# A change to a kernel

A Trainium2 kernel in raw Bass. Each change is traced through the code before it is run; then its result is given, and at the end why.

## The inputs

From the reference program:

~~~python
D_MODEL = 1024
BATCH = 1
SEQ = 256
DEPTH = 2
DEC_BATCH = 8
DEC_SEQ = 8
PAST_LEN = 2048
PAGE_SIZE = 128
N_MEM = 256
D_A = 512
K_A = 31
D_B = 1024
K_B = 4
H_B = 8
BW_B = D_B // H_B
LRU_C = 8.0
D_C = 512
H_C = 4
DH_C = D_C // H_C
N_BRANCH = 3
D_IN = 2 * D_A + 2 * D_B + D_C + N_BRANCH * D_MODEL
SPLITS = (2 * D_A, 2 * D_A + D_B, 2 * D_A + 2 * D_B, 2 * D_A + 2 * D_B + D_C)
D_FF = 2816
N_EXPERTS = 8
TOP_K = 2
D_FF_E = 2816
N_DENSE = (DEPTH + 1) // 2
N_MOE = DEPTH // 2
ALPHA = (2.0 * DEPTH) ** 0.25
BETA = (8.0 * DEPTH) ** -0.25
LN_EPS = 1e-5
kernel_name = 'hybrid_conv_rglru_memxattn_decoder_step'
~~~

The reference program's inputs, by name, type and shape:

~~~text
x_prompt: float32 [1, 256, 1024]
x_sample: float32 [8, 8, 1024]
state_conv_a: float32 [2, 8, 30, 512]
state_conv_b: float32 [2, 8, 3, 1024]
state_rglru: float32 [2, 8, 1024]
cache_mem_k: float32 [2, 8, 256, 4, 128]
cache_mem_v: float32 [2, 8, 256, 4, 128]
mem_prompt: float32 [1, 256, 1024]
w_in: float32 [2, 1024, 6656]
b_in: float32 [2, 6656]
w_conv_a: float32 [2, 31, 512]
b_conv_a: float32 [2, 512]
ln_a_g: float32 [2, 512]
ln_a_b: float32 [2, 512]
w_a_out: float32 [2, 512, 1024]
w_conv_b: float32 [2, 4, 1024]
b_conv_b: float32 [2, 1024]
w_rg_a: float32 [2, 8, 128, 128]
b_rg_a: float32 [2, 1024]
w_rg_x: float32 [2, 8, 128, 128]
b_rg_x: float32 [2, 1024]
lru_lambda: float32 [2, 1024]
w_b_out: float32 [2, 1024, 1024]
w_mem_kv: float32 [2, 1024, 1024]
w_c_out: float32 [2, 512, 1024]
w_mix_out: float32 [2, 1024, 1024]
ln1_g: float32 [2, 1024]
ln1_b: float32 [2, 1024]
w_ff_gate: float32 [1, 1024, 2816]
w_ff_up: float32 [1, 1024, 2816]
w_ff_down: float32 [1, 2816, 1024]
w_router: float32 [1, 1024, 8]
b_router: float32 [1, 8]
w_e_gate: float32 [1, 8, 1024, 2816]
w_e_up: float32 [1, 8, 1024, 2816]
w_e_down: float32 [1, 8, 2816, 1024]
ln2_g: float32 [2, 1024]
ln2_b: float32 [2, 1024]
~~~

## The kernel

This version passes the check below. Parts that the changes do not touch are left out, as marked.

~~~python
from contextlib import ExitStack
import concourse.bass as bass
from concourse import mybir
F32 = mybir.dt.float32
F32R = mybir.dt.float32r
I32 = mybir.dt.int32
U32 = mybir.dt.uint32
ALU = mybir.AluOpType
ACT = mybir.ActivationFunctionType
AX = mybir.AxisListType
P = 128
DEPTH = 2
D = 1024
KT = D // P
SEQ, DEC, DSEQ = 256, 8, 8
NSAMP = DEC * DSEQ
T = SEQ + NSAMP
TOK = [0, 128, T - 128]
DUP = 64
N_MEM = 256
D_A, K_A = 512, 31
D_B, K_B = 1024, 4
D_C, H_C = 512, 4
JA, JB, JC = D_A // P, D_B // P, D_C // P
D_IN = 2 * D_A + 2 * D_B + D_C + 3 * D
D_FF = 2816
FT = D_FF // P
NE = 8
CAP = T // 2
CAP_B = CAP - P
NO_ROW = 4096
ALPHA = (2.0 * DEPTH) ** 0.25
EPS = 1e-5
QSCALE = float(P) ** -0.5
LN_STEPS = len(TOK)
HIST = 1 + JB + 2 + JA
SLOTS = 6
E_SLOTS = 11
SPLITS = 3
AHEAD = 2
UNIT = 1024
SBUF_FIRST, SBUF_END = 16512, 229344
BANKS = 8
TURN = (2, 0, 1)
MEAN_AFTER = 2
TAIL, HEAD = T, T + NSAMP
LAST = 3
SCORES = [0, 1, 2, 3, 8, 4, 5, 6, 7, 9]
BRANCHES = [(2, "yc"), (0, "ya"), (1, "yb")]
SEG_A = K_A - 1 + DSEQ
SEG_B = K_B - 1 + DSEQ
LEN_A = K_A - 1 + SEQ + DEC * SEG_A
LEN_B = K_B - 1 + SEQ + DEC * SEG_B
_c = 0
COL = {}
# ... lines 56 to 60 left out
NCOL = _c
PAIR = 2 * UNIT
CHUNKS = [[2 * j, 2 * j + 1] for j in range(5)] + [[FT // 2 - 1]]
NJ = len(CHUNKS)
POSITIONS = []
# ... lines 66 to 69 left out
NPOS = len(POSITIONS)
HI_A, HI_B, LO_B, LO_A = slice(0, P), slice(P, CAP), slice(CAP, CAP + CAP_B), slice(CAP + CAP_B, 2 * CAP)
BOTH_B, HI = slice(P, CAP + CAP_B), slice(0, CAP)
AT = {_key: _n for _n, _key in enumerate(POSITIONS)}
MID = 3 * len(CHUNKS[0])
SLOT_OF = [1, 2, 3, 4] + (NJ - 2) * [0, 1, 2, 3, 4, 5] + [1, 2, 3, 0, 5]
RING_ROW = {_s: _n for _n, _s in enumerate(dict.fromkeys(SLOT_OF))}
E_RING = 6
SPLIT_AHEAD, LOAD_AHEAD = 5, 10
BANK_G, BANK_U, BANK_T, BANK_X, BANK_D, BANK_DB = 0, 1, 2, 3, 4, 6
XT_TILES = [(BANK_G, 0, 3), (BANK_X, 3, 3), (BANK_U, 6, 2)]
def unit_at(n):
    kind, f = POSITIONS[n]
    return {"gate": 4 * f, "up": 4 * f + 2, "down": 2 * FT + 2 * f}[kind]
def before_in_slot(m):
    q = m - 1
    while SLOT_OF[q % NPOS] != SLOT_OF[m % NPOS]:
        q -= 1
    return q
def fills_of(slot, n=NPOS):
    return sum(s == slot for s in SLOT_OF[:n])
assert len(SLOT_OF) == NPOS
assert all(m - before_in_slot(m) >= SPLIT_AHEAD for m in range(NPOS))
ZA_U, ZA_G, ZB, ZG, ZQ, ZM = 0, JA, 2 * JA, 2 * JA + JB, 2 * JA + 2 * JB, 2 * JA + 2 * JB + JC
class Tile:
    def __init__(self, bank, use):
        self.bank, self.use, self.done = bank, use, None
class Plan:
    def __init__(self):
        self.steps = 0
        self.tiles = {}
        self.next_bank = 0
        self.uses = [0] * BANKS
        self.unit_done = []
        self.unit_of = {}
        self.split = {}
    def tile(self, *key, bank=None):
        if bank is None:
            bank = self.next_bank
            self.next_bank = (bank + 1) % BANKS
        self.tiles[key] = Tile(bank, self.uses[bank])
        self.uses[bank] += 1
    def step(self, closes=(), unit=None, split=False):
        self.steps += 1
        for key in closes:
            if key not in self.tiles:
                self.tile(*key)
            self.tiles[key].done = self.steps
        if unit is not None:
            self.unit_of[unit] = len(self.unit_done)
            if split:
                self.split[len(self.unit_done)] = len(self.split)
            self.unit_done.append(self.steps)
    def rows(self, l, name, n_units):
        for n in range(6):
            self.tile(l, name, n)
        for k in range(n_units - LAST):
            self.step((), (l, name, k), split=True)
        for t in TURN:
            if t == TURN[-1]:
                for k in range(n_units - LAST, n_units - 1):
                    self.step((), (l, name, k), split=True)
            self.step([(l, name, 2 * t), (l, name, 2 * t + 1)],
                      (l, name, n_units - 1) if t == TURN[-1] else None, split=t == TURN[-1])
    def raw_unit(self, *key):
        self.unit_of[key] = len(self.unit_done)
        self.unit_done.append(self.steps)
def make_plan():
    p = Plan()
    for l in range(DEPTH):
# ... lines 140 to 147 left out
        for m in range(2):
            p.tile(l, "v", m)
# ... lines 150 to 152 left out
        for n in range(2):
            p.tile(l, "ss", n, bank=turns_of[n])
        for b in range(DEC):
            p.tile(l, "zb", b, bank=turns_of[2 + 2 * (b % 3)])
            p.tile(l, "ps", b, bank=turns_of[3 + 2 * (b % 3)])
# ... lines 158 to 165 left out
        for h in range(H_C):
            p.tile(l, "o", h)
        others = [(p.next_bank + n) % BANKS for n in range(4)]
        p.tile(l, "mean", 0, bank=others[0])
        for n in range(KT):
            p.tile(l, "g", 2, n, bank=others[(n + 1) % 4])
        p.tile(l, "var", 0, bank=others[(KT + 1) % 4])
# ... lines 173 to 206 left out
def trunk(nc, x0, x0T, chan, rows, hist, stream, router_w, router_b, experts,
# ... lines 208 to 211 left out
    with ExitStack() as ctx:
        sbuf_at = [SBUF_FIRST]
        def place(name, shape, at, dt=F32):
            return nc.alloc_sbuf_tensor_at(name, shape, dt, offset=at)
        def sb(name, shape, dt=F32):
            n = 4
            for d in shape[1:]:
                n *= d
            at = sbuf_at[0]
            sbuf_at[0] += (n + 31) // 32 * 32
            assert sbuf_at[0] <= SBUF_END, name
            return place(name, shape, at, dt)
        def sem(name):
            return ctx.enter_context(nc.semaphore(name))
        psum = ctx.enter_context(nc.psum_tensor("psum", [P, BANKS, 512], F32))
# ... lines 227 to 259 left out
        x_rows = nc.dram_tensor("x_rows", [T, D], F32, kind="Internal").ap()
        out_acc = nc.dram_tensor("out_acc", [T, D], F32, kind="Internal").ap()
        ARENA = 28248
# ... lines 263 to 265 left out
        def cut(n, a=None):
            at = off[0]
            off[0] += n
            assert off[0] <= ARENA
            v = arena[:, at:at + n]
            return v.rearrange("p (a b) -> p a b", a=a) if a else v
        def cut_r(name, n, a):
            v = place(name, [P, a, n // a], arena_at + 4 * off[0], F32R)
            off[0] += n
            assert off[0] <= ARENA
            return v
        def share(n, *names):
            at = arena_at + 4 * off[0]
            return [cut(n)] + [place(name, [P, a, c], at, F32R) for name, a, c in names]
        def blocks_of(v, a, n):
            return v[:, 0:a * n].rearrange("p (a b) -> p a b", a=a)
# ... lines 282 to 333 left out
        sg_b = cut(512)
        ys_b = arena[:, off[0] - 1024:off[0]]
        h_b = cut(512)
        rows_a = cut(D)
        off[0] = 2 * E_RING * PAIR
        wr = cut(KT * NE, KT)
        brow = cut(NE)
        lgT = cut(T)
        lg = cut(3 * NE, 3)
        top = cut(3 * 8, 3)
        topf = cut(3 * 2, 3)
        gate2 = cut(3 * 2, 3)
        den = cut(3)
        m1 = cut(3 * NE, 3)
        m2 = cut(3 * NE, 3)
        hit = cut(3 * NE, 3)
        count = cut(NE)
        nmax = cut(2)
        rows_b = lnp[:, 0, :]
        zero = place("zero", [P, 512], lnp_at + 4 * (D + 3 * CAP), F32R)
        pick = lnp[:, 1, 0:3 * CAP].rearrange("p (t c) -> p t c", t=3)
        xe = place("xe", [P, KT, 2 * CAP], xth_at, F32R)
        hT = place("hT", [P, 2, 4, 2 * CAP], xtl_at, F32R)
        xT = place("xT", [P, KT, T], xtl_at)
        e_ring = place("e_ring", [P, E_RING, 2, UNIT], ring_at)
        eps_c = sb("eps_c", [P, 1])
        stats = sb("stats", [P, 3, 2, 6])
        mv = sb("mv", [P, 3, 4])
        lamw = sb("lamw", [P, 6, DEPTH, JB])
        topi = sb("topi", [P, 3, 8], U32)
        slot_full = [sem(f"slot_full{s}") for s in range(SLOTS)]
        e_full = [sem(f"e_full{s}") for s in range(E_RING)]
        hi_e, lo_e, mm_e = sem("hi_e"), sem("lo_e"), sem("mm_e")
        sig_done, gated_done, hid_done = sem("sig_done"), sem("gated_done"), sem("hid_done")
        ht_done, hth_done, htl_done = sem("ht_done"), sem("hth_done"), sem("htl_done")
        xt_done, xeh_done, xel_done = sem("xt_done"), sem("xeh_done"), sem("xel_done")
        idx_mm, idx_done, rows_landed = sem("idx_mm"), sem("idx_done"), sem("rows_landed")
        out_moved, ys_done, turn_done, scur_done = (sem("out_moved"), sem("ys_done"), sem("turn_done"),
                                                    sem("scur_done"))
        acc_back = [sem(f"acc_back{t}") for t in range(3)]
        x_scaled, acc_in, gate_cur, ys_sum = sem("x_scaled"), sem("acc_in"), sem("gate_cur"), sem("ys_sum")
        hb_ready, hb_sum = sem("hb_ready"), sem("hb_sum")
        fetch_begun, scatter_begun = sem("fetch_begun"), sem("scatter_begun")
        xc_ready = sem("xc_ready")
        mm_done = sem("mm_done")
        evac = [sem(f"evac{b}") for b in range(BANKS)]
        x_in, par_in = sem("x_in"), sem("par_in")
        xt_in = [sem("xt_in0"), sem("xt_in1")]
        memh_ready, meml_ready = sem("memh_ready"), sem("meml_ready")
        xtl_ready, xn_ready = sem("xtl_ready"), sem("xn_ready")
        oh_ready = sem("oh_ready")
        sah_ready, sal_ready = sem("sah_ready"), sem("sal_ready")
        hgh_ready, hgl_ready = sem("hgh_ready"), sem("hgl_ready")
        lo_moved = sem("lo_moved")
        mgh_ready, mgl_ready = sem("mgh_ready"), sem("mgl_ready")
        ln_in = sem("ln_in")
        hi_done, lo_done = sem("hi_done"), sem("lo_done")
        xth_ready = sem("xth_ready")
        dhh_ready, dhl_ready = sem("dhh_ready"), sem("dhl_ready")
        hist_in, hist_small_in = sem("hist_in"), sem("hist_small_in")
        router_in = sem("router_in")
        kv_out, tail_a_out, tail_b_out, h_out, y_out = (sem("kv_out"), sem("tail_a_out"), sem("tail_b_out"),
                                                        sem("h_out"), sem("y_out"))
        const_step, const_ready = sem("const_step"), sem("const_ready")
        hist_ready = sem("hist_ready")
        tails_ready = sem("tails_ready")
        htail_ready = sem("htail_ready")
        dve_step = sem("dve_step")
        dve_placed, act_placed = sem("dve_placed"), sem("act_placed")
        spl_exp, spl_ready = sem("spl_exp"), sem("spl_ready")
        spl_ask = sem("spl_ask")
        eps_ready, bn_done, sa_lin, mg_part = sem("eps_ready"), sem("bn_done"), sem("sa_lin"), sem("mg_part")
        lg_zero, pos_read = sem("lg_zero"), sem("pos_read")
        glu_done = sem("glu_done")
        conv_b_done = sem("conv_b_done")
        conv_a_tap = sem("conv_a_tap")
        negmax = sem("negmax")
        probs = sem("probs")
        dev_ready = sem("dev_ready")
# ... lines 413 to 423 left out
        def tile_of(*key):
            return plan.tiles[key]
        def bank(*key):
            return psum[:, plan.tiles[key].bank, :]
        mem_units = [plan.unit_of[l, "mem", n] for l in range(DEPTH) for n in range(2)]
        def filled(eng, *key):
            eng.wait_ge(mm_done, plan.tiles[key].done)
        def emptied(eng, *key):
            t = plan.tiles[key]
            eng.wait_ge(evac[t.bank], t.use + 1)
        def frees(ins, *key):
            ins.then_inc(evac[plan.tiles[key].bank], 1)
        def take(eng, *key):
            t = plan.tiles[key]
            if t.use:
                eng.wait_ge(evac[t.bank], t.use)
        def weights(eng, *key):
            u = plan.unit_of[key]
            slot_wait(eng, u)
            return ring[:, u % SLOTS, :]
        def slot_wait(eng, u):
            eng.wait_ge(slot_full[u % SLOTS], 16 * (u // SLOTS + 1))
        def parts(eng, *key):
            q = plan.split[plan.unit_of[key]]
            eng.wait_ge(lo_done, q + 1)
            return wh[:, q % SPLITS, :], wl[:, q % SPLITS, :]
        split_steps = [plan.unit_done[u] for u in plan.split]
        def make_hi(act, u):
            q = plan.split[u]
            slot_wait(act, u)
            if q >= SPLITS:
                act.wait_ge(mm_done, split_steps[q - SPLITS])
            act.copy(wh[:, q % SPLITS, :], ring[:, u % SLOTS, :]).then_inc(hi_done, 1)
        def make_lo(dve, u):
            q = plan.split[u]
            dve.wait_ge(hi_done, q + 1)
            dve.tensor_tensor(wl[:, q % SPLITS, :], ring[:, u % SLOTS, :], wh[:, q % SPLITS, :].bitcast(F32),
                               ALU.subtract).then_inc(lo_done, 1)
        def last_rows(l, name, n_units):
            return plan.unit_done[plan.unit_of[l, name, n_units - LAST]]
        def near(u, step):
            return (plan.split[u] < sum(done <= step for done in split_steps) + AHEAD and
                    u < sum(done <= step for done in plan.unit_done) + 2 * AHEAD)
        def samp(v):
            return v.rearrange("p (b t) -> p b t", b=DEC)
        def seg_a(j, k, n):
            return ua[:, j, K_A - 1 + SEQ:LEN_A].rearrange("p (b s) -> p b s", b=DEC)[:, :, k:k + n]
        def seg_b(j, k, n):
            return zb[:, j, K_B - 1 + SEQ:LEN_B].rearrange("p (b s) -> p b s", b=DEC)[:, :, k:k + n]
        def col(l, name, n=0, w=1):
            c = COL[name] + n
            return par[:, l, c:c + w]
        def ring_place(m):
            r = RING_ROW[SLOT_OF[m % NPOS]]
            return e_ring[:, (n_units + 2 * r) % SLOTS // 2 if r < SLOTS // 2 else r]
        def e_landed(eng, m, i=0):
            r, wrap = SLOT_OF[m % NPOS], m // NPOS
            eng.wait_ge(e_full[r], i * (16 * fills_of(r)) + 16 * (wrap * fills_of(r) + fills_of(r, m % NPOS) + 1))
        def expert_hi(act, m, i=0):
            e_landed(act, m, i)
            if before_in_slot(m) >= 0 or m >= SPLIT_AHEAD:
                act.wait_ge(mm_e, i * NPOS + max(before_in_slot(m) + 1, 1))
            act.copy(wph[:, SLOT_OF[m % NPOS], :], ring_place(m).rearrange("p u c -> p (u c)")).then_inc(hi_e, 1)
        def expert_lo(dve, m, i=0):
            dve.wait_ge(hi_e, i * NPOS + (m + 1))
            s = SLOT_OF[m % NPOS]
            dve.tensor_tensor(wpl[:, s, :], ring_place(m).rearrange("p u c -> p (u c)"), wph[:, s, :].bitcast(F32),
                              ALU.subtract).then_inc(lo_e, 1)
        def used(eng, kind, f, i):
            eng.wait_ge(mm_e, i * NPOS + (AT[kind, f] + 1))
        def turns(eng, turn):
            eng.wait_ge(nv_ready, 1)
            nv = eng.value_load(nvi[0:1, 0:1], min_val=NE, max_val=2 * NE)
            with eng.Fori(0, nv) as i:
                n = eng.value_load(size[0:1, bass.ds(i, 1)], min_val=0, max_val=1)
                with eng.If(n > 0):
                    turn(i, True)
                with eng.Else():
                    turn(i, False)
            return nv
        def layer_norm_std(act, n, l=None, name=None, ahead=None):
            act.wait_ge(eps_ready, 1)
            act.activation(turn_top[0:1], ones[0:1, 0:1], ACT.Sqrt)
            if name:
                for c in range(2):
                    filled(act, l, name, 4 + c)
                    act.copy(lo_rows[DUP:P, 512 * c:512 * c + 512], bank(l, name, 4 + c)[0:DUP])\
                       .then_inc(lo_moved, 1)
            for m, t in enumerate(TURN):
# ... lines 513 to 523 left out
        def _(sp):
# ... lines 525 to 535 left out
            def load(m, e, i=0):
                first = e * (3 * FT) + unit_at(m % NPOS)
                sp.dma_start(ring_place(m), experts[bass.ds(first, 2)].rearrange("u p c -> p u c"))\
                  .then_inc(e_full[SLOT_OF[m % NPOS]], 16)
# ... lines 540 to 549 left out
            def expert(i, e, last):
                for m in range(LOAD_AHEAD, last):
                    sp.wait_ge(lo_e, i * NPOS + (before_in_slot(m) + 1))
                    load(m, e + 1 if m >= NPOS else e)
            def free_after(i):
                for m in range(NPOS, NPOS + SPLIT_AHEAD):
                    sp.wait_ge(lo_e, i * NPOS + before_in_slot(m) + 1)
                    sp.sem_inc(e_full[SLOT_OF[m % NPOS]], 16)
            with sp.Fori(0, NE - 1) as i:
                expert(i, i, LOAD_AHEAD + NPOS)
# ... lines 560 to 582 left out
        def _(pool):
# ... lines 584 to 639 left out
                pool.dma_start(o_b[l], tails[:, 0:216]).then_inc(tail_b_out, 16)
                pool.wait_ge(h_ready, 4 * (l + 1))
                pool.tensor_copy(tail_h[:, :, 0:1], cb[:, :, SEQ - 1:SEQ]).then_inc(htail_ready, 1)
                pool.tensor_copy(tail_h[:, :, 1:9], cb[:, :, SEQ + DSEQ - 1:T:DSEQ]).then_inc(htail_ready, 1)
                pool.wait_ge(htail_ready, 2 * (l + 1))
                pool.dma_start(o_h[l], tails[:, 216:288]).then_inc(h_out, 16)
                if l == DEPTH - 1:
                    pool.wait_ge(xn_ready, LN_STEPS * (2 * l + 1))
                    pool.dma_start(wr[:], router_w).then_inc(router_in, 16)
                    pool.dma_start(brow, router_b.partition_broadcast(P)).then_inc(router_in, 16)
                pool.wait_ge(x_ready, LN_STEPS * (2 * l + 1))
                if l < DEPTH - 1:
                    pool.dma_start(lnp[:], rows[l, 2:4].partition_broadcast(P)).then_inc(ln_in, 16)
            for t, r in ((0, 0), (1, 0), (2, DUP)):
                pool.dma_start(x_rows[TOK[t] + r:TOK[t] + P], x[r:P, t, :]).then_inc(out_moved, 16)
            pool.wait_ge(out_moved, 48)
            pool.wait_ge(xt_done, 3)
            for t in range(3):
                pool.tensor_scalar(x[:, t, :], x[:, t, :], ALPHA, None, ALU.mult).then_inc(x_scaled, 1)
            pool.wait_ge(x_scaled, 3)
            for t, r in ((0, 0), (1, 0), (2, DUP)):
                pool.dma_start(out_acc[TOK[t] + r:TOK[t] + P], x[r:P, t, :]).then_inc(acc_in, 16)
            def fetch(i):
                pool.wait_ge(idx_done, i + 1)
                pool.sem_inc(fetch_begun, 1)
                pool.indirect_dma_start(rows_a, None, x_rows, bass.IndirectOffsetOnAxis(ap=rows_in[:, 0:1], axis=0),
                                        bounds_check=T - 1, oob_is_err=False).then_inc(rows_landed, 16)
                pool.indirect_dma_start(rows_b[0:CAP_B], None, x_rows,
                                        bass.IndirectOffsetOnAxis(ap=rows_in[0:CAP_B, 1:2], axis=0),
                                        bounds_check=T - 1, oob_is_err=False).then_inc(rows_landed, 16)
            pool.wait_ge(acc_in, 48)
            pool.wait_ge(nv_ready, 1)
            nv = pool.value_load(nvi[0:1, 0:1], min_val=NE, max_val=2 * NE)
            with pool.Fori(0, nv) as i:
                fetch(i + 1)
                pool.wait_ge(ys_done, i * 2 + 2)
                pool.wait_ge(turn_done, i + 1)
                pool.wait_ge(scur_done, i + 1)
                pool.wait_ge(out_moved, i * 32 + 48)
                pool.sem_inc(scatter_begun, 1)
                pool.indirect_dma_start(out_acc, bass.IndirectOffsetOnAxis(ap=rows_out[:, 0:1], axis=0), ys_a, None,
                                        bounds_check=T - 1, oob_is_err=False, compute_op=ALU.add)\
                    .then_inc(out_moved, 16)
                pool.indirect_dma_start(out_acc, bass.IndirectOffsetOnAxis(ap=rows_out[0:CAP_B, 1:2], axis=0),
                                        ys_b[0:CAP_B], None,
                                        bounds_check=T - 1, oob_is_err=False, compute_op=ALU.add)\
                    .then_inc(out_moved, 16)
            pool.wait_ge(xt_done, nv * 3 + 3)
            pool.sem_inc(fetch_begun, 1)
            pool.dma_start(lnp[:], rows[DEPTH - 1, 2:4].partition_broadcast(P)).then_inc(ln_in, 16)
            pool.wait_ge(h_out, 16 * DEPTH)
            pool.wait_ge(kv_out, 32 * DEPTH)
            pool.wait_ge(tail_a_out, 16 * DEPTH)
            pool.wait_ge(tail_b_out, 16 * DEPTH)
        @block.scalar
        def _(act):
            def ident_bias(out, in_, bias):
                return act.activation(out, in_, ACT.Identity, bias=bias)
            queue = list(plan.split)
            def split_for(step):
                while queue and near(queue[0], step):
                    make_hi(act, queue.pop(0))
            for _ in range(10):
                act.sem_inc(act_placed, 1)
            make_hi(act, queue.pop(0))
            for k in range(KT):
                act.wait_ge(xt_in[k // 4], 16)
                act.copy(xTh[:, k], cb[:, k]).then_inc(xth_ready, 1)
                if k == 3:
                    make_hi(act, queue.pop(0))
            make_hi(act, queue.pop(0))
            split_for(tile_of(0, "za", 0).done)
            act.wait_ge(spl_ask, 1)
            act.activation(lamw[:, 1], lamw[:, 0], ACT.Exp).then_inc(spl_exp, 1)
            def scaled(out, l, name, ln, k):
                return act.activation(out, bank(l, name, k)[:, 0:T], ACT.Identity, scale=col(l, ln + "_g", k),
                                      bias=col(l, ln + "_b", k))
            def one_ahead():
                if queue:
                    make_hi(act, queue.pop(0))
            def turned_hi(l, name, ln, first):
                for k in range(KT):
                    if k % 2 == 0:
                        filled(act, l, name, k)
                        if k >= 3:
                            act.wait_ge(xtl_ready, first + k - 2)
                        frees(act.activation(xaff[:, k % 3], bank(l, name, k)[:, 0:T], ACT.Identity,
                                             scale=col(l, ln + "_g", k), bias=col(l, ln + "_b", k)), l, name, k)
                    emptied(act, l, name, k)
                    act.copy(xTh[:, k], xaff[:, k % 3]).then_inc(xth_ready, 1)
                    if k == 3:
                        split_for(tile_of(l, name, 0).done)
            def made(*key):
                split_for(tile_of(*key).done)
                filled(act, *key)
            def hidden_hi(f):
                act.copy(hidden[:, f, HEAD:2 * T], dh[:, f % 2, 0:SEQ]).then_inc(dhh_ready, 1)
                act.copy(hidden[:, f, TAIL:HEAD], dh[:, f % 2, SEQ:T]).then_inc(dhh_ready, 1)
            for l in range(DEPTH):
                for n in range(JA):
                    if n == 3:
                        for m, u in enumerate(mem_units[2 * l:2 * l + 2]):
                            slot_wait(act, u)
                            act.copy(memh[:, 4 * m:4 * m + 4].rearrange("p a b -> p (a b)"), ring[:, u % SLOTS, :])\
                                .then_inc(memh_ready, 1)
                    made(l, "za", 2 * n + 1)
# ... lines 746 to 754 left out
                for n in range(H_C):
                    made(l, "k", n)
                    frees(act.copy(kT[:, n], bank(l, "k", n)[:, 0:N_MEM]), l, "k", n)
                for n in range(2):
                    made(l, "v", n)
                    frees(act.copy(vm[:, n], bank(l, "v", n)), l, "v", n)
                def exponentials(n):
                    key = (l, "ps", n) if n < 8 else (l, "ss", n - 8)
                    split_for(tile_of(*key).done)
                    act.wait_ge(negmax, 10 * l + SCORES.index(n) + 1)
                    frees(act.activation(pp[:, n], bank(*key)[:, 0:N_MEM], ACT.Exp, bias=stat[:, 20 + n:21 + n],
                                         scale=QSCALE, accum_out=stat[:, 30 + n:31 + n]), *key)
# ... lines 767 to 785 left out
                for n in range(H_C + 1):
                    made(l, "pt", n)
                    frees(act.copy(pT[:, n], bank(l, "pt", n)), l, "pt", n)
                def gates_of(br, n, before):
                    made(l, "g", br, n)
                    if before:
                        emptied(act, l, before, n)
                    frees(act.activation(gz[:, n], bank(l, "g", br, n)[:, 0:T], ACT.Sigmoid,
                                         bias=col(l, "b_in", ZM + KT * br + n)), l, "g", br, n)
# ... lines 795 to 798 left out
                for n in range(H_C):
                    made(l, "o", n)
                    act.copy(oTh[:, n], bank(l, "o", n)[:, 0:T]).then_inc(oh_ready, 1)
                made(l, "var", 0)
                frees(act.activation(dev, bank(l, "var", 0)[:, 0:T], ACT.Sqrt, scale=1.0 / D_A,
# ... lines 804 to 810 left out
                for n in range(JA):
                    act.wait_ge(lna_done, JA * l + n + 1)
                    act.copy(sah[:, n], sa[:, n]).then_inc(sah_ready, 1)
                split_for(tile_of(l, "yc", KT - 1).done)
                act.wait_ge(spl_ready, 1)
# ... lines 816 to 843 left out
                for n in range(KT):
                    gates_of(1, n, "ya")
                    act.wait_ge(hg_ready, JB * l + n + 1)
                    act.copy(hgh[:, n], gg[:, n]).then_inc(hgh_ready, 1)
                for n in range(KT):
                    split_for(tile_of(l, "yb", n).done)
                    act.wait_ge(mg_ready, KT * l + n + 1)
                    act.copy(merged[:, n, HEAD:2 * T], mg[:, n, 0:SEQ]).then_inc(mgh_ready, 1)
                    act.copy(merged[:, n, TAIL:HEAD], mg[:, n, SEQ:T]).then_inc(mgh_ready, 1)
                split_for(last_rows(l, "mix", KT))
                layer_norm_std(act, 2 * l, l, "mix", one_ahead)
# ... lines 855 to 859 left out
                        if f >= 2:
                            emptied(act, l, "g", f - 2)
                        act.activation(dsig[:, f % 2], bank(l, "g", f)[:, 0:T], ACT.Sigmoid).then_inc(dsig_ready, 1)
                        if f:
                            split_for(tile_of(l, "u", f - 1).done)
                            emptied(act, l, "u", f - 1)
                            hidden_hi(f - 1)
                    split_for(tile_of(l, "u", FT - 1).done)
                    emptied(act, l, "u", FT - 1)
                    hidden_hi(FT - 1)
                    split_for(last_rows(l, "down", FT))
                    layer_norm_std(act, 2 * l + 1, l, "down", one_ahead)
                    turned_hi(l, "xt2", "ln2", 2 * KT)
                else:
                    for k in range(KT):
                        filled(act, l, "xt", k)
                        frees(scaled(xT[:, k], l, "xt", "ln1", k), l, "xt", k)
            expert_hi(act, 0)
            filled(act, "router")
            frees(act.copy(lgT[0:NE], bank("router")[0:NE, 0:T]), "router")
            expert_hi(act, 1)
            act.wait_ge(top_ready, 1)
            act.activation(gate2[:, :, 1], gate2[:, :, 0], ACT.Exp).then_inc(exp_ready, 1)
            def rows_hi(i, n):
                b, k, nk = XT_TILES[n]
                act.wait_ge(xt_done, i * 3 + (n + 1))
                act.copy(xe[:, k:k + nk, HI], psum[:, b, 0:nk * CAP].rearrange("p (k c) -> p k c", k=nk))\
                   .then_inc(xeh_done, 1)
            for n in range(3):
                rows_hi(0, n)
            for m in range(2, SPLIT_AHEAD):
                expert_hi(act, m)
            def turn(i, big):
                act.activation(turn_top[0:1], ones[0:1, 0:1], ACT.Sigmoid)
                if not big:
                    act.sem_inc(hb_ready, NJ)
                def gate_chunk(j):
                    w = 2 * P * len(CHUNKS[j])
                    used(act, "gate", CHUNKS[j][-1], i)
                    if big and j == 0:
                        act.wait_ge(out_moved, i * 32 + 48)
                    if big:
                        act.copy(gate_b[0:CAP_B, 0:w], psum[CAP_B:2 * CAP_B, BANK_X, 0:w])
                    act.activation((sg_e if big else h_b)[:, 0:w], psum[:, BANK_G, 0:w], ACT.Sigmoid)\
                       .then_inc(sig_done, 1)
                def up_chunk(j):
                    w = 2 * P * len(CHUNKS[j])
                    act.wait_ge(gated_done, i * NJ + (j + 1))
                    act.activation(sg_b[0:CAP_B, 0:w], gate_b[0:CAP_B, 0:w], ACT.Sigmoid)
                    used(act, "up", CHUNKS[j][-1], i)
                    act.copy(h_b[0:CAP_B, 0:w], psum[CAP_B:2 * CAP_B, BANK_T, 0:w]).then_inc(hb_ready, 1)
                def hidden_hi(j):
                    nf = 2 * len(CHUNKS[j])
                    act.wait_ge(ht_done, i * NJ + (j + 1))
                    if big:
                        act.copy(hT[:, j // (NJ - 1), 0:nf, HI_B],
                                 psum[:, BANK_U, 0:nf * CAP_B].rearrange("p (f c) -> p f c", f=nf))
                    act.copy(hT[:, j // (NJ - 1), 0:nf, HI_A],
                             psum[:, BANK_T, 0:nf * P].rearrange("p (f c) -> p f c", f=nf)).then_inc(hth_done, 1)
                for n, (kind, f) in enumerate(POSITIONS):
                    j = f // 2
                    begins, ends = f == CHUNKS[j][0], f == CHUNKS[j][-1]
                    if kind == "gate" and begins and j == NJ - 1:
                        hidden_hi(j - 1)
                    if kind == "gate" and (begins if j == 0 else ends):
                        gate_chunk(j)
                    if big and kind == "up" and ends:
                        up_chunk(j)
                    expert_hi(act, n + SPLIT_AHEAD, i)
                    if kind == "gate" and begins and 0 < j < NJ - 1:
                        hidden_hi(j - 1)
                    if n == AT["down", CHUNKS[NJ - 2][0]]:
                        rows_hi(i + 1, 0)
                        hidden_hi(NJ - 1)
                    if n == AT["down", CHUNKS[NJ - 2][-1]]:
                        rows_hi(i + 1, 1)
                        rows_hi(i + 1, 2)
                act.wait_ge(gate_cur, i + 1)
                used(act, "down", FT // 2 - 1, i)
                if big:
                    for c in range(2):
                        act.copy(ys_b[0:CAP_B, 512 * c:512 * c + 512], psum[CAP_B:2 * CAP_B, BANK_DB + c, :])
                for c in range(2):
                    act.activation(ys_a[:, 512 * c:512 * c + 512], psum[:, BANK_D + c, :], ACT.Copy,
                                   scale=gate_out[:, 0:1]).then_inc(ys_done, 1)
            turns(act, turn)
            layer_norm_std(act, 2 * DEPTH - 1)
        @block.vector
        def _(dve):
            for _ in range(24):
                dve.sem_inc(dve_placed, 1)
            steps = [0]
            def link(ins):
                steps[0] += 1
                ins.then_inc(dve_step, 1)
                dve.wait_ge(dve_step, steps[0])
            def mac(out, in0, scalar, in1):
                return dve.scalar_tensor_tensor(out=out, in0=in0, scalar=scalar, in1=in1, op0=ALU.mult, op1=ALU.add)
            def over(v, n):
                return v.unsqueeze(1).to_broadcast([P, n, v.shape[-1]])
            def spread(n, v, t):
                for c in range(2):
                    dve.bn_stats(stats[:, t, c], v[:, t, 512 * c:512 * c + 512]).then_inc(bn_done, 1)
                dve.wait_ge(bn_done, 6 * n + 2 * TURN.index(t) + 2)
                dve.bn_aggr(mv[:, t, 0:2], stats[:, t]).then_inc(var_ready, 1)
            def norm_terms(n, m):
                t = TURN[m]
                dve.wait_ge(std_ready, 3 * n + m + 1)
                link(dve.reciprocal(mv[:, t, 2:3], mv[:, t, 2:3]))
                dve.tensor_scalar(mv[:, t, 3:4], mv[:, t, 0:1], mv[:, t, 2:3], -1.0, ALU.mult, ALU.mult)\
                   .then_inc(nmr_ready, 1)
            def gain_bias(n, v, ahead=()):
                dve.wait_ge(xn_ready, 3 * (n + 1))
                dve.wait_ge(ln_in, 16 * (n + 1))
                for t in range(4):
                    if t < len(ahead):
                        split_at(*ahead[t])
                    if t < 3:
# ... lines 978 to 984 left out
                def low(k):
                    dve.wait_ge(xth_ready, first + k + 1)
                    dve.tensor_tensor(xTl[:, k], xaff[:, k % 3], xTh[:, k].bitcast(F32), ALU.subtract)\
                       .then_inc(xtl_ready, 1)
# ... lines 989 to 1022 left out
            def hidden_lo(f):
                dve.wait_ge(dhh_ready, 2 * f + 2)
                dve.tensor_tensor(hidden[:, f, 0:SEQ], dh[:, f % 2, 0:SEQ], hidden[:, f, HEAD:2 * T].bitcast(F32),
                                  ALU.subtract)
                dve.tensor_tensor(hidden[:, f, SEQ:T], dh[:, f % 2, SEQ:T], hidden[:, f, TAIL:HEAD].bitcast(F32),
                                  ALU.subtract).then_inc(dhl_ready, 1)
            queue = list(plan.split)
            def split_for(step):
                while queue and near(queue[0], step):
                    make_lo(dve, queue.pop(0))
            def split_at(*key):
                split_for(tile_of(*key).done)
# ... lines 1035 to 1104 left out
                def tap(k):
                    dve.wait_ge(conv_a_tap, K_A * l + k)
                    for j in range(JA):
                        w = col(l, "w_conv_a", K_A * j + k)
                        mac(ca[:, j, 0:SEQ], ua[:, j, k:k + SEQ], w, ca[:, j, 0:SEQ])
                        ins = mac(samp(ca[:, j, SEQ:T]), seg_a(j, k, DSEQ), w, samp(ca[:, j, SEQ:T]))
                    ins.then_inc(conv_a_tap, 1)
                def largest(n):
                    key = (l, "ps", n) if n < 8 else (l, "ss", n - 8)
                    filled(dve, *key)
                    link(dve.reduce_max(stat[:, 10 + n:11 + n], bank(*key)[:, 0:N_MEM], AX.X))
                    dve.tensor_scalar(stat[:, 20 + n:21 + n], stat[:, 10 + n:11 + n], -QSCALE, None,
                                      ALU.mult).then_inc(negmax, 1)
                def probabilities():
                    for n in range(2, 10):
                        emptied(dve, *((l, "ps", n) if n < 8 else (l, "ss", n - 8)))
                    link(dve.reciprocal(stat[:, 40:50], stat[:, 30:40]))
                    for n in range(10):
                        dve.tensor_scalar(pp[:, n], pp[:, n], stat[:, 40 + n:41 + n], None, ALU.mult)\
                           .then_inc(probs, 1)
# ... lines 1125 to 1179 left out
                def add_gated(br, yk, n, done):
                    filled(dve, l, yk, n)
                    emptied(dve, l, "g", br, n)
                    frees(dve.tensor_tensor(part[:, n % 2], bank(l, yk, n)[:, 0:T], gz[:, n], ALU.mult), l, yk, n)
                    emptied(dve, l, yk, n)
                    dve.tensor_tensor(mg[:, n], mg[:, n], part[:, n % 2], ALU.add).then_inc(done, 1)
# ... lines 1186 to 1237 left out
                def merged_lo(n):
                    dve.wait_ge(mgh_ready, 2 * (KT * l + n + 1))
                    dve.wait_ge(mg_ready, KT * l + n + 1)
                    dve.tensor_tensor(merged[:, n, 0:SEQ], mg[:, n, 0:SEQ], merged[:, n, HEAD:2 * T].bitcast(F32),
                                      ALU.subtract)
                    dve.tensor_tensor(merged[:, n, SEQ:T], mg[:, n, SEQ:T], merged[:, n, TAIL:HEAD].bitcast(F32),
                                      ALU.subtract).then_inc(mgl_ready, 1)
# ... lines 1245 to 1284 left out
            dve.memset(gate_next[:], 0.0)
            dve.memset(ys_b, 0.0)
            dve.memset(zero[:].bitcast(F32), 0.0)
            dve.memset(rows_in[:], 0)
# ... lines 1289 to 1341 left out
            def choose(i):
                dve.tensor_copy(values[:, :, 2:3], share_of[:, :, bass.ds(i, 1)])
                for t in range(3):
                    dve.tensor_scalar(pick[:, t, :], iota[:], slot[:, t, bass.ds(i, 1)], None,
                                      ALU.is_equal).then_inc(pick_ready, 1)
            def rows_chosen(i, chosen):
                dve.wait_ge(idx_mm, i + 1)
                dve.tensor_copy(rows_in[:, 0:1], chosen[:, 0:1])
                dve.tensor_copy(rows_in[0:CAP_B, 1:2], chosen[0:CAP_B, 3:4])
                dve.tensor_copy(gate_next[:, 0:1], chosen[:, 2:3])
                dve.tensor_copy(gate_next[0:CAP_B, 1:2], chosen[0:CAP_B, 5:6])
                dve.tensor_scalar(rows_next[:, 0:1], chosen[:, 1:2], float(NO_ROW), None, ALU.add)
                dve.tensor_scalar(rows_next[0:CAP_B, 1:2], chosen[0:CAP_B, 4:5], float(NO_ROW), None,
                                  ALU.add).then_inc(idx_done, 1)
            def rows_lo(i, n):
                b, k, nk = XT_TILES[n]
                dve.wait_ge(xeh_done, i * 3 + (n + 1))
                turned = psum[:, b, 0:nk * CAP].rearrange("p (k c) -> p k c", k=nk)
                dve.tensor_tensor(xe[:, k:k + nk, LO_B], turned[:, :, P:CAP], xe[:, k:k + nk, HI_B].bitcast(F32),
                                  ALU.subtract)
                dve.tensor_tensor(xe[:, k:k + nk, LO_A], turned[:, :, 0:P], xe[:, k:k + nk, HI_A].bitcast(F32),
                                  ALU.subtract).then_inc(xel_done, 1)
# ... lines 1364 to 1371 left out
            def turn(i, big):
                def gate_chunk(j):
                    w = 2 * P * len(CHUNKS[j])
                    dve.wait_ge(sig_done, i * NJ + (j + 1))
                    if big:
                        dve.tensor_tensor(gate_b[0:CAP_B, 0:w], psum[0:CAP_B, BANK_X, 0:w], gate_b[0:CAP_B, 0:w],
                                          ALU.add)
                    sg = sg_e if big else h_b
                    dve.tensor_tensor(sg[:, 0:w], psum[:, BANK_G, 0:w], sg[:, 0:w], ALU.mult)\
                       .then_inc(gated_done, 1)
# ... lines 1382 to 1399 left out
                def hidden_lo(j):
                    nf = 2 * len(CHUNKS[j])
                    dve.wait_ge(hth_done, i * NJ + (j + 1))
                    if big:
                        dve.tensor_tensor(hT[:, j // (NJ - 1), 0:nf, LO_B],
                                          psum[:, BANK_U, 0:nf * CAP_B].rearrange("p (f c) -> p f c", f=nf),
                                          hT[:, j // (NJ - 1), 0:nf, HI_B].bitcast(F32), ALU.subtract)
                    dve.tensor_tensor(hT[:, j // (NJ - 1), 0:nf, LO_A],
                                      psum[:, BANK_T, 0:nf * P].rearrange("p (f c) -> p f c", f=nf),
                                      hT[:, j // (NJ - 1), 0:nf, HI_A].bitcast(F32), ALU.subtract).then_inc(htl_done, 1)
                for n, (kind, f) in enumerate(POSITIONS):
                    j = f // 2
                    begins, ends = f == CHUNKS[j][0], f == CHUNKS[j][-1]
                    if n == AT["gate", 2]:
                        dve.tensor_copy(gate_out[:], gate_next[:]).then_inc(gate_cur, 1)
                        dve.tensor_copy(rows_out[:], rows_next[:]).then_inc(scur_done, 1)
                        dve.wait_ge(gate_cur, i + 1)
                        dve.wait_ge(scur_done, i + 1)
                        rows_chosen(i + 1, psum[:, BANK_X, 0:6])
                    if kind == "gate" and begins and j == NJ - 1:
                        hidden_lo(j - 1)
                    if kind == "gate" and (begins if j == 0 else ends):
                        gate_chunk(j)
                    if kind == "up" and ends:
                        up_chunk(j)
                    expert_lo(dve, n + SPLIT_AHEAD, i)
                    if n == 0:
                        dve.wait_ge(idx_done, i + 1)
                        choose(i + 1)
                    if kind == "gate" and begins and 0 < j < NJ - 1:
                        hidden_lo(j - 1)
                    if n == AT["down", CHUNKS[NJ - 2][0]]:
                        rows_lo(i + 1, 0)
                        hidden_lo(NJ - 1)
                    if n == AT["down", CHUNKS[NJ - 2][-1]]:
                        rows_lo(i + 1, 1)
                        rows_lo(i + 1, 2)
                if big:
                    dve.wait_ge(ys_done, i * 2 + 2)
                    for c in range(2):
                        dve.tensor_tensor(ys_b[0:CAP_B, 512 * c:512 * c + 512], psum[0:CAP_B, BANK_DB + c, :],
                                          ys_b[0:CAP_B, 512 * c:512 * c + 512], ALU.add).then_inc(ys_sum, 1)
                    dve.wait_ge(ys_sum, i * 2 + 2)
                    dve.tensor_scalar(ys_b[0:CAP_B], ys_b[0:CAP_B], gate_out[0:CAP_B, 1:2], None, ALU.mult)
                else:
                    dve.sem_inc(hb_sum, NJ)
                    dve.sem_inc(ys_sum, 2)
                dve.memset(turn_end[:], 0.0).then_inc(turn_done, 1)
            turns(dve, turn)
            n = 2 * DEPTH - 1
            dve.wait_ge(ln_in, 16 * (n + 1))
            for t in TURN:
                dve.wait_ge(acc_back[t], 16)
                spread(n, x, t)
            for m, t in enumerate(TURN):
                dve.wait_ge(var_ready, 3 * n + m + 1)
                dve.scalar_tensor_tensor(out=x[:, t, :], in0=x[:, t, :], scalar=mv[:, t, 0:1], in1=lnp[:, 0, :],
                                         op0=ALU.subtract, op1=ALU.mult).then_inc(xc_ready, 1)
                dve.wait_ge(std_ready, 3 * n + m + 1)
                link(dve.reciprocal(mv[:, t, 2:3], mv[:, t, 2:3]))
                dve.wait_ge(xc_ready, m + 1)
                mac(x[:, t, :], x[:, t, :], mv[:, t, 2:3], lnp[:, 1, :]).then_inc(x_ready, 1)
        @block.tensor
        def _(pe):
            def product(out, lhs, rhs, k, n, **kw):
                return pe.matmul(out, lhs, rhs, start=(k == 0), stop=(k == n - 1), **kw)
            def step(ins):
                ins.then_inc(mm_done, 1)
            def blocks(key, hi, lo, width, kt=KT, unit=None, turned=None):
                h, low = (v.rearrange("p (k n) -> p k n", n=P) for v in (unit or parts(pe, *key)))
                take(pe, *key)
                for k in range(kt):
                    if turned is not None:
                        pe.wait_ge(xtl_ready, turned + k + 1)
                    out = bank(*key)[:, 0:width]
                    pe.matmul(out, h[:, k], hi[:, k], start=(k == 0), stop=False)
                    pe.matmul(out, h[:, k], lo[:, k], start=False, stop=False)
                    ins = pe.matmul(out, low[:, k], hi[:, k], start=False, stop=(k == kt - 1))
                step(ins)
# ... lines 1479 to 1510 left out
            def turn_x(l, name, n):
                for m, t in enumerate(TURN):
                    pe.wait_ge(xn_ready, 3 * (n - 1) + m + 1)
                    for k in range(KT):
                        if m == 0:
                            take(pe, l, name, k)
                        ins = pe.transpose(bank(l, name, k)[:, TOK[t]:TOK[t] + P], x[:, t, P * k:P * k + P],
                                           ident[:])
                        if m == 2:
                            step(ins)
# ... lines 1521 to 1656 left out
            def choose(i, chosen):
                pe.wait_ge(pick_ready, i * 3 + 3)
                for t in range(3):
                    product(chosen[:, 0:3], pick[:, t, 0:P], values[:, t, :], t, 3)
                for t in range(3):
                    ins = product(chosen[0:CAP_B, 3:6], pick[:, t, P:CAP], values[:, t, :], t, 3)
                ins.then_inc(idx_mm, 1)
            def rows_turned(i, n):
                b, k0, nk = XT_TILES[n]
                pe.wait_ge(rows_landed, i * 32)
                for k in range(k0, k0 + nk):
                    c = CAP * (k - k0)
                    pe.transpose(psum[:, b, c:c + P], rows_a[:, P * k:P * k + P], ident[:])
                for k in range(k0, k0 + nk):
                    c = CAP * (k - k0)
                    ins = pe.transpose(psum[:, b, c + P:c + CAP], rows_b[0:CAP_B, P * k:P * k + P],
                                       ident[0:CAP_B, 0:CAP_B])
                ins.then_inc(xt_done, 1)
# ... lines 1675 to 1683 left out
            def turn(i, big):
                def split_of(kind, f, n, at):
                    m = AT[kind, f]
                    pe.wait_ge(lo_e, at + (m + n))
                    s = SLOT_OF[m]
                    return [v[:, s:s + n].rearrange("p s (u c) -> p (s u) c", u=2) for v in (wph, wpl)]
                def triple(out, hi, lo, h, low, first, final):
                    pe.matmul(out, hi, h, start=first, stop=False, skip_group_check=True)
                    pe.matmul(out, lo, h, start=False, stop=False, skip_group_check=True)
                    return pe.matmul(out, hi, low, start=False, stop=final, skip_group_check=True)
                def packed(bank_b, cs, both, hi, h, low, first, final):
                    pe.matmul(psum[0:2 * CAP_B, bank_b, cs], both, h, start=first, stop=final, skip_group_check=True)
                    return pe.matmul(psum[0:CAP_B, bank_b, cs], hi, low, start=False, stop=final,
                                     skip_group_check=True)
# ... lines 1698 to 1710 left out
                def into_b(kind, j, b, at):
                    n = len(CHUNKS[j])
                    h, low = split_of(kind, CHUNKS[j][0], n, at)
                    for k in range(KT):
                        ks = slice(P * k, P * k + P)
                        ins = packed(b, slice(0, 2 * P * n), xe[:, k, BOTH_B], xe[:, k, HI_B], h[:, :, ks],
                                     low[:, :, ks], k == 0, k == KT - 1)
                    ins.then_inc(mm_e, n)
                def clear_down():
                    for c in range(2):
                        pe.matmul(psum[:, BANK_D + c, :], zero[:, 0:P], zero[:], start=True, stop=False,
                                  skip_group_check=True)
                        if big:
                            pe.matmul(psum[0:2 * CAP_B, BANK_DB + c, :], zero[:, 0:2 * CAP_B], zero[:], start=True,
                                      stop=False, skip_group_check=True)
                def down(f, at, hidden):
                    h, low = split_of("down", f, 1, at)
                    for u in range(2):
                        th = hidden[:, 2 * (f % 2) + u]
                        final = f == FT // 2 - 1 and u == 1
                        for c in range(2):
# ... lines 1732 to 1734 left out
                            if big:
                                ins = packed(BANK_DB + c, slice(0, 512), th[:, BOTH_B], th[:, HI_B], h[:, u, cs],
                                             low[:, u, cs], False, final)
                    ins.then_inc(mm_e, 1)
                def turn_hidden(nf, at):
                    pe.wait_ge(hid_done, at)
                    for n in range(nf):
                        ins = pe.transpose(psum[:, BANK_T, P * n:P * n + P], h_e[:, P * n:P * n + P], ident[:])
                    if big:
                        for n in range(nf):
                            ins = pe.transpose(psum[:, BANK_U, CAP_B * n:CAP_B * n + CAP_B],
                                               h_b[0:CAP_B, P * n:P * n + P], ident[0:CAP_B, 0:CAP_B])
                    ins.then_inc(ht_done, 1)
# ... lines 1748 to 1797 left out
def _blocks(w):
    k, n = w.shape
    return w.reshape(k // P, P, n // P, P).transpose(2, 1, 0, 3).reshape(n // P, P, k)
def _halves(w):
    return w.reshape(4, P, 4, 2, P).transpose(2, 1, 3, 0, 4).reshape(4, P, UNIT)
def _ffn(gate, up, down):
    import numpy as np
    g, u = (_blocks(a).reshape(FT // 2, 2, P, UNIT) for a in (gate, up))
    return np.concatenate([np.concatenate([g, u], 1).reshape(2 * FT, P, UNIT), down.reshape(FT, P, UNIT)])
# ... lines 1807 to 1822 left out
def _channels(v):
    import numpy as np
    v = np.moveaxis(v, -1, 1)
    return v.reshape(DEPTH, v.shape[1] // P, P, -1).transpose(0, 2, 1, 3).reshape(DEPTH, P, -1)
def kernel(**inputs):
# ... lines 1828 to 1850 left out
    args = [nc.dram_tensor(n, v.shape, F32, kind="ExternalInput").ap() for n, v in arrays.items()]
    args += [nc.dram_tensor(n, s, F32, kind="ExternalOutput").ap() for n, s in outs.items()]
# ... lines 1853 to 1863 left out
~~~

## The check

Each version is built for the chip and then run in the instruction-level simulator with its race detector on. The run must end, and the outputs must be finite and agree with the reference within bounds. A version can fail by a data race, a semaphore race, a deadlock, NaN or inf, wrong values, a read of memory that it has not written, or a refusal by the build. The simulator fills memory that was never written with NaN and refuses most reads of bytes that still belong to an earlier tile.

## Change 1, to the kernel above

~~~diff
--- before.py
+++ after.py
@@ -373,6 +373,7 @@
         acc_back = [sem(f"acc_back{t}") for t in range(3)]
         x_scaled, acc_in, gate_cur, ys_sum = sem("x_scaled"), sem("acc_in"), sem("gate_cur"), sem("ys_sum")
         hb_ready, hb_sum = sem("hb_ready"), sem("hb_sum")
+        yb_moved = sem("yb_moved")
         fetch_begun, scatter_begun = sem("fetch_begun"), sem("scatter_begun")
         xc_ready = sem("xc_ready")
         mm_done = sem("mm_done")
@@ -673,13 +674,14 @@
             with pool.Fori(0, nv) as i:
                 fetch(i + 1)
                 pool.wait_ge(ys_done, i * 2 + 2)
-                pool.wait_ge(turn_done, i + 1)
                 pool.wait_ge(scur_done, i + 1)
                 pool.wait_ge(out_moved, i * 32 + 48)
                 pool.sem_inc(scatter_begun, 1)
                 pool.indirect_dma_start(out_acc, bass.IndirectOffsetOnAxis(ap=rows_out[:, 0:1], axis=0), ys_a, None,
                                         bounds_check=T - 1, oob_is_err=False, compute_op=ALU.add)\
                     .then_inc(out_moved, 16)
+                pool.wait_ge(turn_done, i + 1)
+                pool.sem_inc(scatter_begun, 1)
                 pool.indirect_dma_start(out_acc, bass.IndirectOffsetOnAxis(ap=rows_out[0:CAP_B, 1:2], axis=0),
                                         ys_b[0:CAP_B], None,
                                         bounds_check=T - 1, oob_is_err=False, compute_op=ALU.add)\
@@ -893,6 +895,7 @@
                 act.activation(turn_top[0:1], ones[0:1, 0:1], ACT.Sigmoid)
                 if not big:
                     act.sem_inc(hb_ready, NJ)
+                    act.sem_inc(yb_moved, 2)
                 def gate_chunk(j):
                     w = 2 * P * len(CHUNKS[j])
                     used(act, "gate", CHUNKS[j][-1], i)
@@ -938,7 +941,8 @@
                 used(act, "down", FT // 2 - 1, i)
                 if big:
                     for c in range(2):
-                        act.copy(ys_b[0:CAP_B, 512 * c:512 * c + 512], psum[CAP_B:2 * CAP_B, BANK_DB + c, :])
+                        act.copy(ys_b[0:CAP_B, 512 * c:512 * c + 512], psum[CAP_B:2 * CAP_B, BANK_DB + c, :])\
+                           .then_inc(yb_moved, 1)
                 for c in range(2):
                     act.activation(ys_a[:, 512 * c:512 * c + 512], psum[:, BANK_D + c, :], ACT.Copy,
                                    scale=gate_out[:, 0:1]).then_inc(ys_done, 1)
@@ -1435,7 +1439,7 @@
                         rows_lo(i + 1, 1)
                         rows_lo(i + 1, 2)
                 if big:
-                    dve.wait_ge(ys_done, i * 2 + 2)
+                    dve.wait_ge(yb_moved, i * 2 + 2)
                     for c in range(2):
                         dve.tensor_tensor(ys_b[0:CAP_B, 512 * c:512 * c + 512], psum[0:CAP_B, BANK_DB + c, :],
                                           ys_b[0:CAP_B, 512 * c:512 * c + 512], ALU.add).then_inc(ys_sum, 1)
~~~

### Trace

1. The diff, by hunk.
- A new semaphore `yb_moved` is added.
- Pool: `wait_ge(turn_done, i + 1)` moves from before the `ys_a` scatter to before the `ys_b` scatter, and a second `sem_inc(scatter_begun, 1)` is added.
- Scalar, small turn: `act.sem_inc(yb_moved, 2)` at the start.
- Scalar, big turn: each of the two copies from banks 6 and 7 into `ys_b` increments `yb_moved` by 1.
- Vector, big turn: the wait on `ys_done` becomes `yb_moved >= i * 2 + 2`.

2. Does the first scatter lose a producer? It reads `ys_a`, `rows_out` and `out_acc`. `ys_a` is covered by `ys_done >= 2i+2`: 2 at i=0, 10 at i=4, 32 at i=15. `rows_out` is covered by `scur_done >= i+1`. Earlier additions to `out_acc` are covered by `out_moved >= 32i+48`. `turn_done` covered the vector work on `ys_b`, which this scatter does not read. This closes.

3. The second scatter reads `ys_b`. The vector adds, the `ys_sum` wait and the gate multiplication precede `memset(turn_end)`, whose completion increments `turn_done`. The wait still stands before this scatter. Neither scatter waited for the other before, and the next turn waits for both through the total: 48, 80, 112. This closes for the moved wait.

4. `scatter_begun` now rises by 2 per turn. No printed line waits on it. Parts of `turn` and of the scalar and vector code are left out, so a waiter there cannot be judged.

5. PSUM: the vector additions on banks 6 and 7 can now overlap the scalar activations on banks 4 and 5. The Trainium skill (PSUM) says that different banks do not collide. Both scalar reads of banks 6 and 7 are counted before a vector read if only the copies supply the count. Both engines may read `gate_out`, and the scalar engine writes only `ys_a` there. The bank question closes on that condition.

6. Could `gate_out` be overwritten early in the next turn? The vector copy at `AT["gate", 2]` follows `gate_chunk(0)`, which waits on `sig_done >= i * NJ + 1`. That increment comes from a later scalar engine instruction than the `ys_a` activations. The Trainium skill (PSUM) calls the scalar engine queue strict FIFO, so the reads are over.

7. Counts of `yb_moved`: every turn adds 2. At i=0 big, the wait is 2; at i=4 big, it is 10; at i=15 big, it is 32. Totals match whichever branches run, so no deadlock comes from the count.

8. Which increments can meet the wait? Take turn 4 big and turn 5 small. `yb_moved` enters turn 4 at 8 and the vector waits for 10. After `used(act, "down", ...)` the scalar engine receives two copies, two activations, then turn 5's `turn_top` activation and `act.sem_inc(yb_moved, 2)`. No printed scalar wait stands between the copies and this increment; the loop edge and `value_load` concern registers, not completion of the copies.

9. Is `sem_inc` ordered behind those copies? The Trainium skill (PSUM) says that semaphore operations run on the sequencer, which waits only for dispatch of prior engine instructions. Five engine instructions fit in the scalar queue of depth 8. The increment can make 8 into 10 with both copies unfinished. The vector wait then passes, the addition reads `ys_b` before the copy lands, and both engines may read bank 6. The early increment is the first fault.

10. Does `hb_ready`, incremented just above in the same way, show that this is safe? Its last big increment comes in `up_chunk`, followed by scalar waits on `ht_done`. Its vector consumers lie partly in left-out lines, yet several cross-engine waits separate it from the next turn. `yb_moved` has none after its copies. The likeness does not close step 9.

11. Does a big turn precede a small one? `size[0:1, bass.ds(i, 1)]` picks the branch at run time, and its values are not printed. With 640 choices over eight experts the mean is 80, and a big turn seems to need more than 128 rows. A run without a big-to-small pair would not meet the fault. The added vector wait exists only in big turns.

12. Removing `ys_done` from the vector side also removes an indirect order to anyone waiting on `ys_sum`. The small branch raises `ys_sum` without `ys_done`, so `ys_sum` cannot guard banks 4 and 5 for small turns. The tensor waits are left out.

13. Forecast: the moved scatter is sound on the printed lines. The fault met first would be the sequencer increment of a small turn satisfying the previous big turn's wait. It depends on the sequence of sizes, so it is probable rather than certain.

Verdict before the run: it fails with a semaphore race (chance of passing: 45 in 100).

### Result

The version failed with a semaphore race.

~~~text
SemaphoreRace: Activation (I-3709) increments semaphore 140:yb_moved from 2 to 4 and is not ordered after DVE (I-6901)'s wait for it >= 2, which can be met by Activation (I-3702) (incremented it to 1), Activation (I-3703) (incremented it to 2) and also by this update: on hardware the wait may pass after either.
~~~

## Trying a fix

Steps 8 and 9 found it: I-3709 is the small turn's `act.sem_inc(yb_moved, 2)`, 2 to 4; I-3702 and I-3703 are the preceding big turn's copies; I-6901 is that turn's vector wait. The increment belongs behind `gate_cur`, which the vector engine raises after that wait.

~~~diff
--- before.py
+++ after.py
@@ -896,5 +896,4 @@
                 if not big:
                     act.sem_inc(hb_ready, NJ)
-                    act.sem_inc(yb_moved, 2)
                 def gate_chunk(j):
                     w = 2 * P * len(CHUNKS[j])
@@ -944,4 +943,6 @@
                         act.copy(ys_b[0:CAP_B, 512 * c:512 * c + 512], psum[CAP_B:2 * CAP_B, BANK_DB + c, :])\
                            .then_inc(yb_moved, 1)
+                else:
+                    act.sem_inc(yb_moved, 2)
                 for c in range(2):
                     act.activation(ys_a[:, 512 * c:512 * c + 512], psum[:, BANK_D + c, :], ACT.Copy,
~~~

The small turn's increment now follows `act.wait_ge(gate_cur, i + 1)`. The vector engine supplies that count in the same turn, after every earlier `yb_moved` wait, so the increment is ordered behind them. Each turn still adds 2, and no new wait can deadlock. Remaining risks are left-out waits: one on `scatter_begun` now sees two counts per turn, and one on `ys_sum` no longer inherits `ys_done` order in big turns. Passing is likely. Chance of passing: 80 in 100.

The patched version passed the check.

The run confirms that the moved `sem_inc` removes the reported race in the checked run; the patched version was not run on a chip. The patch cures the fault: `gate_cur` supplies an order that was missing, every turn still adds 2, and both the split scatters and the narrower vector wait stay. The forecast's waiters on `scatter_begun` and `ys_sum` are guesses at left-out lines, and the second `scatter_begun` increment was not tested alone.

## Why change 1 failed

For a wait for at least a count, an increment that it did not count is safe when ordered after the wait, or after the increments that it counted. Before the change the vector engine waited on `ys_done`. Every such increment sits on an `activation` behind the scalar engine's wait on `gate_cur`, so the next turn's could not come early.

A chip can be harmed (not run): the addition may read `ys_b` before the copy lands. Banks 6 and 7 add no collision: `CAP_B` is 32, so the copies read partitions 32 to 63 and the additions partitions 0 to 31, which are different quadrants.

The trace in hindsight. The forecast of a semaphore race was right. Steps 8 and 9 decided it; the example there, 8 to 10 at turn 4, is the same kind of pair as the reported one. Step 9's worry about bank 6, and the condition in step 5 on the reads of banks 6 and 7, fall away as a collision, because the two engines read different quadrants. The result settles step 11's doubt: the checked run meets a big turn followed by a small one. The patched version keeps the moved `turn_done` wait and both `scatter_begun` increments, in line with steps 2 and 3. Steps 4, 10 and 12 leaned partly on left-out lines.

To carry over. When a branch tops up a semaphore with a bare `sem_inc` to stand in for increments attached to engine instructions, check that it is ordered after the previous turn's wait, or after the increments which that wait counts, not only that the totals per turn agree.
